# A change to a kernel

A Trainium2 kernel in Tile. Each change is traced through the code before it is run; then its result is given, and at the end why.

## The inputs

From the reference program:

~~~python
D_MODEL = 1024
BATCH = 1
SEQ = 1024
DEPTH = 2
GRID_W = 64
CTX_LEN = 256
HEAD_DIM = 64
M_HEADS = 4
M_WIDTH = M_HEADS * HEAD_DIM
NA_HEADS = 8
NA_WIDTH = NA_HEADS * HEAD_DIM
LRU_WIDTH = D_MODEL - M_WIDTH - NA_WIDTH
LRU_BLOCKS = 4
LRU_BLOCK = LRU_WIDTH // LRU_BLOCKS
N_GATES = 4 * M_HEADS
M_COLS = 4 * M_WIDTH + N_GATES
NA_COLS = 3 * NA_WIDTH
LRU_COLS = 2 * LRU_WIDTH
IN_COLS = M_COLS + NA_COLS + LRU_COLS
MLP_HIDDEN = 4 * D_MODEL
CHUNK = 64
WIN_R_MAX = 8
WIN_C = 16
RPB_R = 2 * WIN_R_MAX - 1
RPB_C = 2 * WIN_C - 1
CONV_W = 4
CONV_LEFT = 2
LRU_C = 8.0
ROPE_BASE = 10000.0
EPS = 1e-6
kernel_name = 'hybrid_mlstm_natten_rglru_dit_block'
~~~

The reference program's inputs, by name, type and shape:

~~~text
x: float32 [1, 1024, 1024]
c: float32 [1, 1024]
ctx: float32 [1, 256, 1024]
c_ctx: float32 [1024]
w_mod: float32 [2, 1024, 6144]
b_mod: float32 [2, 6144]
norm1_g: float32 [2, 1024]
norm2_g: float32 [2, 1024]
w_in: float32 [2, 1024, 3088]
mlstm_gate_b: float32 [2, 4, 4]
mlstm_norm_g: float32 [2, 256]
na_q_norm_g: float32 [2, 64]
na_k_norm_g: float32 [2, 64]
na_rpb: float32 [2, 8, 15, 31]
lru_conv_w: float32 [2, 4, 256]
lru_conv_b: float32 [2, 256]
lru_w_a: float32 [2, 2, 4, 64, 64]
lru_b_a: float32 [2, 2, 256]
lru_w_x: float32 [2, 2, 4, 64, 64]
lru_b_x: float32 [2, 2, 256]
lru_lambda: float32 [2, 2, 256]
w_out: float32 [2, 1024, 1024]
w_mlp1: float32 [2, 1024, 4096]
w_mlp2: float32 [2, 4096, 1024]
~~~

## The kernel

This version passes the check below. Parts that the changes do not touch are left out, as marked.

~~~python
import math
from contextlib import ExitStack, nullcontext
from types import SimpleNamespace
import numpy as np
import concourse.bass as bass
import concourse.tile as tile
from concourse import mybir
from concourse._compat import with_exitstack
F32 = mybir.dt.float32
F32R = mybir.dt.float32r
I32 = mybir.dt.int32
BF16 = mybir.dt.bfloat16
AF = mybir.ActivationFunctionType
OP = mybir.AluOpType
AX = mybir.AxisListType
PSUM = bass.MemoryType.PSUM
DRAM = bass.MemoryType.DRAM
P = 128
# ... lines 19 to 21 left out
NCTX = 256
NLAT = 1024
NTOK = NCTX + NLAT
# ... lines 25 to 31 left out
BLKS = [(0, 256, True), (256, 512, False), (768, 512, False)]
def host_consts():
    t = np.arange(NLAT)
    row = (t // 64).astype(np.float32)
# ... lines 36 to 45 left out
    cs = np.stack([np.tile(cos.T, (2, 1)), np.tile(sin.T, (2, 1))], axis=1)
    ident = np.eye(P, dtype=np.float32)
    flip = np.ascontiguousarray(ident[::-1])
# ... lines 49 to 53 left out
    for ct, (q0, k0) in enumerate(((0, 0), (16, 8), (48, 32))):
        for icp in range(16):
            qc = q0 + 15 - icp
            w0 = min(max(qc - 8, 0), 48)
            kc = k0 + np.arange(32)
# ... lines 59 to 76 left out
def backbone_kernel(ctx: ExitStack, tc: tile.TileContext, I, out, dbg=None):
    nc = tc.nc
    dbg = dbg if dbg is not None else {}
    pe, dve, act, pool, sp = nc.tensor, nc.vector, nc.scalar, nc.gpsimd, nc.sync
# ... lines 81 to 87 left out
    def nm(s):
        seq[0] += 1
        return f"{s}_{seq[0]}"
# ... lines 91 to 96 left out
    sm = ctx.enter_context(tc.tile_pool(name="sm", bufs=2))
# ... lines 98 to 102 left out
    def bank(tag):
        if len(tag) > 1:
            turn[tag] = turn.get(tag, -1) + 1
            tag = tag[turn[tag] % len(tag)]
        return ps.tile([P, 512], F32, name=nm("ps" + tag), tag="ps" + tag, bufs=PSB[tag])
    idj = cp.tile([P, 2, P], F32, name="idj")
    sp.dma_start(idj, I["k_idj"])
    ident = idj[:, 0]
    flip = idj[:, 1]
# ... lines 112 to 136 left out
        for _ in range(3):
# ... lines 138 to 149 left out
    def load_w(src, shape, early=False):
# ... lines 151 to 157 left out
        for i, s_ in enumerate(srcs):
# ... lines 159 to 165 left out
    def w_fm(w, l, c0, r0=0, kt=KT, cols=P):
# ... lines 167 to 208 left out
    def mod_step(l, j, rawpool, bufs, ptag, i=None):
# ... lines 210 to 220 left out
        if i == 3:
# ... lines 222 to 225 left out
            tv = t.rearrange("p (i g v) -> p i v g", i=4, g=4)[:, :, 0:2]
# ... lines 227 to 234 left out
            else:
                dve.tensor_reduce(mo, tv, axis=AX.X, op=OP.add)
                dve.tensor_tensor(mo, mo, cols_l[l][:, 13 + j:17 + j].unsqueeze(2).to_broadcast([P, 4, 2]),
# ... lines 238 to 240 left out
    def mod_pairs(l, j0, j1, rawpool, ptag):
        for j in range(j0, j1, 2):
            raws = []
            for i in range(2):
                raw = rawpool.tile([P, KT, P], F32, name=nm("mr"), tag="mr", bufs=2)
                sp.dma_start(raw, I["w_mod"][l, :, (j + i) * P:(j + i + 1) * P].rearrange("(k p) c -> p k c", p=P))
                raws.append(raw)
            yield
            if j % 4 == 0:
                macc[0] = bank(ptag)
# ... lines 251 to 259 left out
            if j % 4 == 2:
                s = raws[0][:, 0:4]
                dve.tensor_copy(s, t.rearrange("p (i c) -> p i c", i=4))
                for i in range(4):
                    pe.transpose(t[:, i * P:(i + 1) * P], s[:, i], ident)
                mo = modt[l][:, j - 2:j + 2]
                dve.tensor_reduce(mo, t.rearrange("p (i g v) -> p i v g", i=4, g=4)[:, :, 0:2], axis=AX.X, op=OP.add)
                dve.tensor_tensor(mo, mo, cols_l[l][:, 14 + j:18 + j].unsqueeze(2).to_broadcast([P, 4, 2]), op=OP.add)
    msum = []
    def mod_step_e(l, j, rawpool, bufs):
# ... lines 270 to 275 left out
        for v in range(nv):
            a = rawpool.tile([P, P], F32, name=nm("ma"), tag="ma", bufs=4)
            s = cact[:, :, v:v + 1]
            dve.tensor_scalar(a, raw[:, 0], s[:, 0], None, op0=OP.mult)
            for k in range(1, KT):
                dve.scalar_tensor_tensor(a, raw[:, k], s[:, k], a, op0=OP.mult, op1=OP.add)
            msum.append(a)
# ... lines 283 to 285 left out
    def mod_sum(l, j, ns):
        t = bank("c")
        with tc.issue_after(lastpe[0]):
            for i in range(4):
                pe.transpose(t[:, i * P:(i + 1) * P], msum[i], ident)
# ... lines 291 to 293 left out
        dve.tensor_tensor(mo, mo, cols_l[l][:, 16 + j:16 + j + ns].unsqueeze(2).to_broadcast([P, ns, nv]), op=OP.add)
    modq = []
    def tick(n=1):
        d = None
        for _ in range(n):
# ... lines 299 to 308 left out
    def mod_scale(l, which, k0=0, k1=KT):
        nv = 1 if l == DEPTH - 1 and which == 1 else 2
        if k0 == 0:
            scl[l, which] = cp.tile([P, KT, nv], F32, name=f"scl{l}{which}")
        g = cols_l[l][:, 64 + 8 * which + k0:64 + 8 * which + k1]
        sc = modt[l][:, 8 + 24 * which + k0:8 + 24 * which + k1, 0:nv]
        dve.scalar_tensor_tensor(scl[l, which][:, k0:k1], sc, 1.0, g.unsqueeze(2).to_broadcast([P, k1 - k0, nv]),
                                 op0=OP.add, op1=OP.mult)
    def xhat_tiles(bi):
        n = BLKS[bi][1]
        xp = [p_ for n_, _, p_ in xbs if n_ == ("B" if bi == 2 else "A")][0]
# ... lines 320 to 322 left out
    def stat_add(acc, bi, xk, k, tp):
        off, n, _ = BLKS[bi]
        if k == 0:
            if not acc:
                acc["all"] = tp.tile([P, NTOK], F32, name=nm("acc"), tag="yr")
# ... lines 328 to 333 left out
    def stat_of(acc, bi):
        nt = BLKS[bi][1] // P
        st = bank("c")
        for i in range(nt):
            pe.transpose(st[:, i * P:(i + 1) * P], acc[bi][:, i * P:(i + 1) * P], ident)
        s = sm.tile([P, nt], F32, name=nm("st"), tag="st")
        dve.tensor_reduce(s, st[:, :nt * P].rearrange("p (i c) -> p i c", i=nt), axis=AX.X, op=OP.add)
        return s
    def norm_block(l, which, bi, xt, ss, tp, res, acc=None):
        n = BLKS[bi][1]
        nt = n // P
        v = 1 if BLKS[bi][2] else 0
        SH = modt[l][:, 24 * which:24 * which + 8]
        rs = rsqrt_mean(ss, nt, 1.0 / D, f"nr{nt}")
        rb = bank("b")
        for i in range(nt):
            pe.transpose(rb[:, i * P:(i + 1) * P], rs[:, i:i + 1].to_broadcast([P, P]), ident)
# ... lines 351 to 353 left out
        for k in range(KT):
            if not acc:
                t = tp.tile([P, 512], F32, name=nm("nt"), tag="nsq", bufs=3)[:, :n]
            elif k % 2:
                t = acc[bi]
            else:
                t = bank("b")[:, :n]
            dve.scalar_tensor_tensor(t, xt[:, k], A[:, k, v:v + 1], rb[:, :n], op0=OP.mult, op1=OP.mult)
            act.activation(hi[:, k], t, AF.Identity, bias=SH[:, k, v:v + 1])
            dve.scalar_tensor_tensor(lo[:, k], t, SH[:, k, v:v + 1], hi[:, k].bitcast(F32),
                                     op0=OP.add, op1=OP.subtract)
            yield
    def run(g):
        for _ in g:
            pass
    wseq = [0]
    def wbank():
        wseq[0] += 1
        return bank("pqaaa")
    def proj_fm(w, X, blks, evac, ks=None, banks="pq"):
        ks = ks or list(range(KT))
        for bi in blks:
            n = BLKS[bi][1]
            t = bank(banks)
# ... lines 378 to 384 left out
    def proj_tm(ws, cols, X, toks, evac, banks="pq"):
        for tt in toks:
            bi = 0 if tt < 2 else (1 if tt < 6 else 2)
            o = tt * P - BLKS[bi][0]
            t = bank(banks)
# ... lines 390 to 415 left out
    with tc.tile_pool(name="entry", bufs=1, reuse_waits="tile") as rp:
# ... lines 417 to 420 left out
        for k in range(0, KT, 2):
            modq.extend((0, j, qp if k == 2 else rp, 5, "pq", i) for i, j in enumerate((k, k + 1, k + 8, k + 9)))
        ssx = rp.tile([P, 10], F32, name=nm("ssx"), tag="ssx")
        def x_tile(bi, i):
            off, n, isc = BLKS[bi]
            xin = rp.tile([P, D], F32, name=nm("xin"), tag="xin", bufs=3)
            src = I["ctx"][0, i * P:(i + 1) * P] if isc else I["x"][0, off - NCTX + i * P:off - NCTX + (i + 1) * P]
            d = sp.dma_start(xin, src)
            for hf in range(2):
                t = bank("a")
                for k in range(4):
                    pe.transpose(t[:, k * P:(k + 1) * P], xin[:, (hf * 4 + k) * P:(hf * 4 + k + 1) * P], ident)
# ... lines 433 to 436 left out
                else:
                    act.activation(dst, srcp, AF.Copy)
# ... lines 439 to 446 left out
        for n_, t_ in enumerate(first):
            x_tile(*t_)
            d = tick(((0,0,0,0,0,0))[n_]) or d
# ... lines 450 to 453 left out
        tg = [[bank("a"), bank("a")], [bank("a"), bank("c")]]
        done = sum((0,0,0,0,0,0))
        for k in range(KT):
            if k % 2 == 0:
                n_ = max(0, min(16, 4 * (k // 2 + 1 + 2)) - done)
                d = tick(n_) or d
                done += n_
# ... lines 461 to 464 left out
            for ct in range(2):
                for bi in (0, 1):
                    n = BLKS[bi][1]
                    for i, (a, b) in enumerate(((0, 0), (0, 1), (1, 0))):
# ... lines 469 to 474 left out
        hold.append(d)
# ... lines 476 to 492 left out
    def tab_expand(l):
        rd, ed = R_d[l], E_d[l]
        for ct, o in enumerate((0, -8, -16)):
            for h in range(8):
                pool.dma_start(ed[h * 16:(h + 1) * 16, ct],
                               bass.AP(tensor=rd.tensor, offset=rd.offset + h * 23 * 64 + 16 + o,
                                       ap=[[1, 16], [64, 23], [1, 32]]))
    def tab_rows(l):
        ed = E_d[l]
        for ct in range(3):
            for h in range(8):
                pool.dma_start(T_d[l][h, ct].rearrange("(a b) n -> a b n", a=8),
                               bass.AP(tensor=ed.tensor, offset=ed.offset + h * 16 * 2208 + ct * 736,
                                       ap=[[32, 8], [2208, 16], [1, 512]]))
    for l in range(DEPTH):
# ... lines 508 to 512 left out
        gq = sm.tile([P, 1], F32, name=nm("gq"), tag="gq")
        dve.scalar_tensor_tensor(gq, cols[:, 102:103], 0.125, cols[:, 103:104], op0=OP.mult, op1=OP.mult)
        nssq = {kd: cp.tile([P, 10, 8], F32, name=nm("ssq"), tag="ssq" + kd, bufs=2) for kd in "qk"}
        rsn = {}
        mods = [iter(())]
        mcount = [0]
        def na_proj(grp, c0, dst, toks, stat):
            ws = [load_w(win[l, h_ * 512:(h_ + 1) * 512, c0 + grp * 256:c0 + grp * 256 + 256]
                         .rearrange("(k p) c -> p k c", p=P), (4, 256), h_ == 0) for h_ in range(2)]
            def ev(t, tt):
                u = sm.tile([P, 256], F32, name=nm("uev"), tag="uev", bufs=4)
                act.activation(u, t, AF.Copy)
                sp.dma_start(dst[tt * P:(tt + 1) * P, grp * 256:(grp + 1) * 256], u)
                if stat is not None:
                    sq = sm.tile([P, 256], F32, name=nm("usq"), tag="uev", bufs=4)
                    act.activation(sq, t, AF.Square)
                    dve.tensor_reduce(stat[:, tt, grp * 4:grp * 4 + 4], sq.rearrange("p (h e) -> p h e", h=4),
                                      axis=AX.X, op=OP.add)
                mcount[0] += 1
                if mcount[0] % 3 == 0:
                    next(mods[0], None)
            proj_tm(ws, 256, X, toks, ev)
        def na_group(grp):
            na_proj(grp, C_NK, u_nk[l], ALLT, nssq["k"])
            na_proj(grp, C_NQ, u_nq[l], QT, nssq["q"])
            na_proj(grp, C_NV, u_nv[l], ALLT, None)
            for kd, toks in (("q", QT), ("k", ALLT)):
                t0 = toks[0]
                x = sm.tile([P, 10, 4], F32, name=nm("sx"), tag="sx")
                ti = sm.tile([P, 10, 4], I32, name=nm("si"), tag="si")
                z = sm.tile([P, 10, 4], F32, name=nm("sz"), tag="sz")
                y = cp.tile([P, 10, 4], F32, name=nm("rsn"), tag=f"rsn{kd}{grp}")
                dve.tensor_scalar(x[:, t0:], nssq[kd][:, t0:, grp * 4:grp * 4 + 4], 1.0 / 64, EPS,
                                  op0=OP.mult, op1=OP.add)
                rsqrt(x[:, t0:], ti[:, t0:], z[:, t0:], y[:, t0:])
                rsn[kd, grp] = y
# ... lines 549 to 560 stand in the diff
                    n = b - a
                    w = n * P
                    ut = npl.tile([P, 4, P], F32, name=nm("ut"), tag="ut", bufs=2)
                    sp.dma_start(ut[:, :n], udr[l][a * P:b * P, hp * P:(hp + 1) * P]
                                 .rearrange("(t p) c -> p t c", p=P))
                    uv = ut[:, :n].rearrange("p t (e d) -> p t e d", e=2)
                    dve.tensor_mul(uv, uv, rsn[kd, grp][:, a:b, h0:h0 + 2].unsqueeze(3).to_broadcast([P, n, 2, 64]))
                    t = bank("b" if hp < 1 else "bbq")
                    rev = kd == "q" and a >= 2
                    for i in range(n):
                        if rev:
                            pos = n - 1 - i
                            tv = t.rearrange("p (b i c) -> p i b c", b=4, i=8)[:, 2 * pos:2 * pos + 2]
                            pe.transpose(tv, ut[:, i], flip)
                        else:
                            pe.transpose(t[:, i * P:(i + 1) * P], ut[:, i], ident)
# ... lines 577 to 645 stand in the diff
                for qt in range(2):
# ... lines 647 to 662 stand in the diff
                        S.append(s_)
                    def yd(t, r, qt=qt):
                        act.activation(yr[:, qt * P:(qt + 1) * P], t, AF.Copy)
# ... lines 666 to 672 stand in the diff
                    hh = hp * 2 + e
                    td = T_d[l]
                    tb_ = npl.tile([P, 2, 384], F32, name=nm("tab"), tag="tab", bufs=4)
                    sp.dma_start(tb_, bass.AP(tensor=td.tensor, offset=td.offset + (hh * 3 + ct) * P * 512,
                                              ap=[[512, P], [128, 2], [1, 384]]))
                    tv = tb_.rearrange("p s (r c) -> p (s r) c", c=32)
                    pool.tensor_add(tv, tv, crm[ct].rearrange("p (r c) -> p r c", c=32))
# ... lines 680 to 710 stand in the diff
                        for e in range(2):
# ... lines 712 to 720 stand in the diff
                                                     op0=OP.add, op1=OP.min, accum_out=m2_)
# ... lines 722 to 729 stand in the diff
                            dst = yr[:, NCTX:].rearrange("p (r c) -> p r c", c=64)[:, 8 * g:8 * g + 8, cs]
                            act.activation(dst, tv, AF.Copy)
# ... lines 732 to 738 stand in the diff
            if not last:
                sp.dma_start(yT_d[l][y0:y0 + P, 0:768], yr[:, 0:768])
            else:
                sp.dma_start(yT_d[l][y0:y0 + P, NCTX:768], yr[:, NCTX:768])
            sp.dma_start(yT_d[l][y0:y0 + P, 768:], yr[:, 768:])
        with tc.tile_pool(name=f"m1_{l}", bufs=1, reuse_waits="tile") as m1:
            phase(f"lru_in{l}")
            with tc.tile_pool(name=f"lru_{l}", bufs=1, reuse_waits="tile") as lp, \
                    tc.tile_pool(name=f"mA_{l}", bufs=1, reuse_waits="tile") as m2:
                PADN = 1286
                CVN = 1283
                xpad = []
                evs = []
                gws = []
                gw_ = lp.tile([P, 2, 2, 2, P], F32, name=nm("gw"), tag="gw")
                gst = lp.tile([P, 2, 2, 2, 64], F32, name=nm("gst"), tag="gst")
                pool.memset(gw_, 0.0)
                for gi, wn in enumerate(("lru_w_a", "lru_w_x")):
                    for ct in range(2):
                        sp.dma_start(gst[:, ct, gi], I[wn][l, :, 2 * ct:2 * ct + 2].rearrange("d b i o -> (b i) d o"))
                for b in range(2):
                    r = slice(64 * b, 64 * b + 64)
                    pool.tensor_copy(gw_[r, :, :, :, r], gst[r])
                gws = [gw_[:, ct] for ct in range(2)]
                for ct in range(2):
                    xpd = lp.tile([P, PADN], F32, name=nm("xpad"), tag="xpad", bufs=2)
                    xpad.append(xpd)
                    dve.memset(xpd[:, 0:2], 0.0)
                    dve.memset(xpd[:, 258:261], 0.0)
                    dve.memset(xpd[:, 1285:1286], 0.0)
                    def ev(t, bi, xpd=xpd):
                        off, n, isc = BLKS[bi]
                        o = 2 if isc else 261 + off - NCTX
                        act.activation(xpd[:, o:o + n], t, AF.Copy)
                    evs.append(ev)
                evg = []
                for ct in range(2):
                    def ev(t, bi, ct=ct):
                        gate_out(l, ct, t, bi)
                    evg.append(ev)
# ... lines 779 to 795 left out
                dve.scalar_tensor_tensor(e4, lam, -1.0, lam, op0=OP.mult, op1=OP.min)
                act.activation(e4, e4, AF.Exp)
                dve.tensor_scalar(s4, e4, 2.0, None, op0=OP.add)
                dve.reciprocal(s4, s4)
                dve.tensor_mul(s4, s4, e4)
                dve.tensor_mul(q4, s4, s4)
                dve.tensor_scalar(p4, q4, 1.0 / 17.0, 1.0 / 15.0, op0=OP.mult, op1=OP.add)
# ... lines 803 to 806 left out
                dve.tensor_scalar(s4, lam, -1.0, 0.0, op0=OP.mult, op1=OP.max)
                dve.scalar_tensor_tensor(p4, p4, 2.0, s4, op0=OP.mult, op1=OP.add)
                dve.tensor_scalar(sp8, p4, 8.0, None, op0=OP.mult)
                dve.tensor_scalar(nsp8, p4, -8.0, None, op0=OP.mult)
                bh = sm.tile([P, 8], F32, name=nm("bh"), tag="bh")
                dve.tensor_scalar(bh, cols[:, 90:98], 0.5, None, op0=OP.mult)
                dve.tensor_scalar(sp8, sp8, 0.5, None, op0=OP.mult)
                dve.tensor_scalar(nsp8, nsp8, 0.5, None, op0=OP.mult)
                for ct in range(2):
                    xpd = xpad[ct]
                    cv = lp.tile([P, CVN], F32, name=nm("cv"), tag="cv", bufs=1)
                    dve.tensor_scalar(cv, xpd[:, 0:CVN], cols[:, 80 + ct:81 + ct], cols[:, 88 + ct:89 + ct],
                                      op0=OP.mult, op1=OP.add)
                    for j in range(1, 4):
                        dve.scalar_tensor_tensor(cv, xpd[:, j:j + CVN], cols[:, 80 + 2 * j + ct:81 + 2 * j + ct], cv,
                                                 op0=OP.mult, op1=OP.add)
                    gw = gws[ct]
                    h = []
                    for d in range(2):
                        c4 = d * 2 + ct
                        gates = []
                        for gi in range(2):
                            gt = lp.tile([P, CVN], F32, name=nm("gt"), tag="r" if gi == 0 else "i", bufs=1 + gi)
                            gates.append(gt)
                            bcol = 4 * gi + c4
                            for (o, n) in ((0, 512), (512, 512), (1024, 259)):
                                t = bank("a")
                                pe.matmul(t[:, :n], gw[:, gi, d], cv[:, o:o + n], start=True, stop=True)
                                act.activation(gt[:, o:o + n], t[:, :n], AF.Tanh, bias=bh[:, bcol:bcol + 1], scale=0.5)
                        r, i_ = gates
                        v = lp.tile([P, CVN], F32, name=nm("lv"), tag="v", bufs=1)
                        act.activation(v, r, AF.Tanh, scale=sp8[:, c4:c4 + 1], bias=sp8[:, c4:c4 + 1])
                        act.activation(r, r, AF.Exp, scale=nsp8[:, c4:c4 + 1], bias=nsp8[:, c4:c4 + 1])
                        a2 = lp.tile([P, CVN], F32, name=nm("a2"), tag="xpad", bufs=2)
                        dve.tensor_mul(a2, r, r)
                        dve.scalar_tensor_tensor(v, a2, 1.0, v, op0=OP.add, op1=OP.mult)
                        dve.scalar_tensor_tensor(i_, i_, 1.0, cv, op0=OP.add, op1=OP.mult)
                        act.activation(v, v, AF.Sqrt, scale=0.25)
                        dve.tensor_mul(v, v, i_)
                        if d == 0:
                            dve.tensor_tensor_scan(i_[:, 0:256], r[:, 0:256], v[:, 0:256], 0.0,
                                                   op0=OP.mult, op1=OP.add)
                            dve.tensor_tensor_scan(i_[:, 259:1283], r[:, 259:1283], v[:, 259:1283], i_[:, 255:256],
                                                   op0=OP.mult, op1=OP.add)
                        else:
                            dve.tensor_tensor_scan(i_[:, 255::-1], r[:, 255::-1], v[:, 255::-1], 0.0,
                                                   op0=OP.mult, op1=OP.add)
                            dve.tensor_tensor_scan(i_[:, 1282:258:-1], r[:, 1282:258:-1], v[:, 1282:258:-1],
                                                   i_[:, 0:1], op0=OP.mult, op1=OP.add)
                        h.append(i_)
                    y0 = 256 + ct * P
                    segs = ((259, 1024, NCTX),) if last else ((0, 256, 0), (259, 1024, NCTX))
                    for (o, n, to) in segs:
                        s = slice(o, o + n)
                        g = lp.tile([P, NLAT], F32, name=nm("g"), tag="xpad", bufs=2)
                        sp.dma_start(g[:, :n], gt_d[l][ct * P:(ct + 1) * P, to:to + n])
                        dve.tensor_add(h[0][:, s], h[0][:, s], h[1][:, s])
                        dve.tensor_mul(h[0][:, s], h[0][:, s], g[:, :n])
                        sp.dma_start(yT_d[l][y0:y0 + P, to:to + n], h[0][:, s])
# ... lines 866 to 868 left out
                qT = [m1.tile([P, NTOK], F32, name=f"qT{l}{p_}", tag=f"qT{p_}") for p_ in range(2)]
                kT = [m1.tile([P, NTOK], F32, name=f"kT{l}{p_}", tag=f"kT{p_}") for p_ in range(2)]
# ... lines 871 to 876 left out
                sp.dma_start(gbias, bass.AP(tensor=gb.tensor, offset=gb.offset + l * 16, ap=[[0, P], [1, 16]]))
                mg = m2.tile([P, 256], F32, name=nm("mg"), tag="mg")
                gg = I["mlstm_norm_g"]
                sp.dma_start(mg, bass.AP(tensor=gg.tensor, offset=gg.offset + l * 256, ap=[[0, P], [1, 256]]))
                pool.tensor_scalar(mg, mg, 0.5, None, op0=OP.mult)
# ... lines 882 to 894 left out
                def ev_og(t, tt):
                    gp = gpad.rearrange("p f (d r) -> p f d r", d=2)
                    for d in range(2):
                        s = slot(d, tt)
                        dst = gp[:, :, d, 0:44].rearrange("p f (h s) -> p f h s", s=11)[:, :, :, s]
                        src = t[:, 256 + 8 * d:264 + 8 * d].rearrange("p (f h) -> p f h", f=2)
                        bsrc = gbias[:, 8 * d:8 * d + 8].rearrange("p (f h) -> p f h", f=2)
                        dve.tensor_add(dst, src, bsrc)
                    if tt in QT:
                        og = sm.tile([P, 256], F32, name=nm("og"), tag="uev", bufs=4)
                        act.activation(og, t[:, 0:256], AF.Tanh, scale=0.5)
                        dve.scalar_tensor_tensor(og, og, 1.0, mg, op0=OP.add, op1=OP.mult)
# ... lines 907 to 909 left out
                def qk_proj(dst, c0, scale, blks):
                    def ev(t, bi):
                        off, n, isc = BLKS[bi]
                        if isc:
                            act.activation(dst[:, off:off + n], t, AF.Copy, scale=scale)
                            tick()
                            return
                        lo_ = off - NCTX
                        raw = m2.tile([P, 512], F32, name=nm("rraw"), tag="rraw", bufs=1)
                        shf = m2.tile([P, 512], F32, name=nm("rshf"), tag="rshf", bufs=1)
                        act.activation(raw, t, AF.Copy, scale=scale)
# ... lines 921 to 926 left out
                    proj_fm(w_fm(win, l, c0), X, blks, ev, banks="pqbb")
                for p_ in range(2):
                    qk_proj(kT[p_], C_MK + p_ * P, 0.125, [0, 1, 2] if p_ == 0 else [2, 1, 0])
                w2v = [load_w(win[l, h_ * 512:(h_ + 1) * 512, C_MV:C_MV + 256].rearrange("(k p) c -> p k c", p=P),
                              (4, 256), h_ == 0) for h_ in range(2)]
                def ev_v(t, tt):
                    act.activation(v1[:, tt, :, 0:64], t.rearrange("p (h e) -> p h e", h=4), AF.Copy)
                    tick()
                proj_tm(w2v, 256, X, ALLT, ev_v, "pqbb")
                for p_ in range(2):
                    qk_proj(qT[p_], C_MQ + p_ * P, 1.0, QB if p_ == 0 else QB[::-1])
                tick(64)
                tab_rows(l)
            with tc.tile_pool(name=f"m2_{l}", bufs=1, reuse_waits="tile") as m2:
# ... lines 941 to 945 left out
                tg = bank("c")
                pe.transpose(tg[:, 0:P], gpad[:, 0], ident)
                pe.transpose(tg[:, P:2 * P], gpad[:, 1], ident)
                ig = row("ig")
                fg = row("r0")
# ... lines 951 to 953 left out
                dve.scalar_tensor_tensor(lf, fg, -1.0, fg, op0=OP.mult, op1=OP.min)
                act.activation(lf, lf, AF.Exp)
                act.activation(lf, lf, AF.Ln, bias=ones[:, 0:1])
                dve.scalar_tensor_tensor(lf, fg, 0.0, lf, op0=OP.min, op1=OP.subtract)
                bc = row("bc")
                ml = row("ml")
                for d in range(2):
                    pr = slice(64 * d, 64 * d + 64)
                    fs = slice(None, None, 1 if d == 0 else -1)
                    dve.tensor_tensor_scan(bc[pr, fs], ones[pr, fs], lf[pr, fs], 0.0, op0=OP.mult, op1=OP.add)
                    dve.tensor_tensor_scan(ml[pr, fs], lf[pr, fs], ig[pr, fs], NEG, op0=OP.add, op1=OP.max)
                ends = sm.tile([P, 3], F32, name=nm("ends"), tag="ends")
                for d in range(2):
                    pr = slice(64 * d, 64 * d + 64)
# ... lines 968 to 970 left out
                tb = bank("c")
                for i in range(2):
                    pe.transpose(tb[:, i * P:(i + 1) * P], ends[:, i:i + 1].to_broadcast([P, P]), ident)
# ... lines 974 to 980 left out
                mend = row("r0")
# ... lines 982 to 984 left out
                dve.tensor_tensor_reduce(out=scr[:, :P - 1], in0=mend[:, :P - 1], in1=ident[:, 1:P], scale=1.0,
                                         scalar=0.0, op0=OP.mult, op1=OP.add, accum_out=mprev)
# ... lines 987 to 992 left out
                for d in range(2):
                    pr = slice(64 * d, 64 * d + 64)
                    e_ = P - 1 if d == 0 else 0
                    dve.tensor_copy(ends[pr, 2:3], arow[pr, e_:e_ + 1])
                wi = row("r0")
# ... lines 998 to 1001 left out
                act.activation(emm, mrow, AF.Exp, scale=-1.0)
# ... lines 1003 to 1005 left out
                for d in range(2):
                    pr = slice(64 * d, 64 * d + 64)
                    e_ = P - 1 if d == 0 else 0
                    dve.tensor_copy(wo[pr], wi[pr, e_:e_ + 1])
                tw = bank("c")
                pe.transpose(tw[:, 0:P], wo.to_broadcast([P, P]), ident)
                pe.transpose(tw[:, P:2 * P], erow, ident)
                pe.transpose(tw[:, 2 * P:3 * P], wsr, ident)
                pe.transpose(tw[:, 3 * P:4 * P], emm, ident)
# ... lines 1015 to 1025 left out
                for i in range(9):
                    for d in range(2):
                        c = order[d][i]
                        tk = bank("a")
                        for p_ in range(2):
                            pe.transpose(tk[:, p_ * P:(p_ + 1) * P], kT[p_][:, c * P:(c + 1) * P], ident)
                        kw = m2.tile([P, 4, 64], F32, name=nm("kw"), tag="kw", bufs=2)
                        dve.tensor_mul(kw, tk[:, 0:256].rearrange("p (h e) -> p h e", h=4),
                                       rows4(wsT, d, c).unsqueeze(2).to_broadcast([P, 4, 64]))
                        td = bank("b")
                        for p_ in range(2):
                            pe.matmul(td[:, p_ * 130:(p_ + 1) * 130],
                                      kw[:, 2 * p_:2 * p_ + 2].rearrange("p h e -> p (h e)"),
                                      v1[:, c, 2 * p_:2 * p_ + 2].rearrange("p h e -> p (h e)"),
                                      start=True, stop=True)
                        for p_ in range(2):
                            for j in range(2):
                                pr = slice(64 * j, 64 * j + 64)
                                dst = CS[pr, d, p_, i, j * 65:j * 65 + 65]
                                upd = td[pr, p_ * 130 + j * 65:p_ * 130 + j * 65 + 65]
                                if i == 0:
                                    dve.tensor_copy(dst, upd)
                                else:
                                    r = rix(d, 2 * p_ + j, c)
# ... lines 1050 to 1059 left out
                for gch in grp:
                    hst = m2.tile([P, 5, 256], F32, name=nm("hst"), tag="hst", bufs=1)
                    ssq = sm.tile([P, 5, 4], F32, name=nm("ssq"), tag="ssq")
                    for gi, c in enumerate(gch):
                        ab = m2.tile([P, 2, 4, P], F32, name=nm("ab"), tag="ab", bufs=2)
                        wb = m2.tile([P, 2, 2, P], F32, name=nm("wb"), tag="wb", bufs=1)
                        for d in range(2):
# ... lines 1067 to 1070 left out
                            for j in range(2):
                                sp.dma_start(wb[64 * j:64 * j + 64, d],
                                               bass.AP(tensor=ra.tensor,
                                                       offset=ra.offset + P * P + (d * 64 + s + 11 * j) * P,
                                                       ap=[[0, 64], [22 * P, 2], [1, P]]))
                        tS = [bank("a"), bank("a")]
# ... lines 1077 to 1092 left out
                        for d in range(2):
# ... lines 1094 to 1096 left out
                            to = bank("b")
# ... lines 1098 to 1110 left out
                            den = tov[:, :, 64]
# ... lines 1112 to 1150 left out
        for hp in range(1):
# ... lines 1152 to 1169 left out
        def oproj(Y, blks, half, wide, evac, pre=None):
            for c2 in range(4):
                cs = slice(c2 * 256, c2 * 256 + 256)
# ... lines 1173 to 1191 left out
        with tc.tile_pool(name=f"na_{l}", bufs=1, reuse_waits="tile") as npl, \
                tc.tile_pool(name=f"yh_{l}", bufs=1, side=sides[0], reuse_waits="tile") as yp:
            def ev_half(t, bi, ct):
# ... lines 1195 to 1197 left out
                src = xT_d[ct * P:(ct + 1) * P, off:off + n]
# ... lines 1199 to 1259 left out
        with tc.tile_pool(name=f"mlp_{l}", bufs=1, reuse_waits="tile") as rp:
# ... lines 1261 to 1288 left out
            def mlp_group(part, g, ng=None):
# ... lines 1290 to 1306 left out
                for c2 in range(KT // 2):
# ... lines 1308 to 1311 left out
                    for cc in range(2):
                        ct = c2 * 2 + cc
                        for bi in part:
# ... lines 1315 to 1328 left out
                            if last and g == NG - 1:
                                off = BLKS[bi][0] - NCTX
                                to = bank("b")
# ... lines 1332 to 1370 left out
def kernel(**inputs):
# ... lines 1372 to 1384 left out
    for i, (shape, dtype) in enumerate(_OUTS):
        dt = _mybir.dt.from_np(_np.dtype(dtype))
        outs.append(nc.dram_tensor(f"out_{i}_dram", shape, dt, kind="ExternalOutput").ap())
# ... lines 1388 to 1391 left out
~~~

## The check

Each version is built for the chip and then run in the instruction-level simulator with its race detector on. The run must end, and the outputs must be finite and agree with the reference within bounds. A version can fail by a data race, a semaphore race, a deadlock, NaN or inf, wrong values, a read of memory that it has not written, or a refusal by the build. The simulator fills memory that was never written with NaN and refuses most reads of bytes that still belong to an earlier tile. Tile gives a tile its slot at its first write; tiles of one tag take their slots in the order in which the code first writes them, while other ready work may be reordered; a deadlock over slots is found when the kernel is built.

## Change 1, to the kernel above

~~~diff
--- before.py
+++ after.py
@@ -549,12 +549,9 @@
         def na_prep(hp, npl, stacks):
             grp = hp // 2
             h0 = (hp % 2) * 2
-            QS = [npl.tile([P, NTOK], F32R, name=nm("QS"), tag="QS%d" % (hp % 2), bufs=2) for _ in range(2)]
-            KH = [npl.tile([P, NTOK], F32R, name=nm("KH"), tag="KH%d" % (hp % 2), bufs=2) for _ in range(2)]
-            KL = [npl.tile([P, NTOK], F32R, name=nm("KL"), tag="KL%d" % (hp % 2), bufs=2) for _ in range(2)]
-            stacks += [QS, KH, KL]
-            own = [slice(0, 64), slice(64, 128)]
-            oth = [slice(64, 128), slice(0, 64)]
+            QH, QL, KH, KL = (npl.tile([P, NTOK], F32R, name=nm(n_), tag=n_, bufs=2)
+                              for n_ in ("QH", "QL", "KH", "KL"))
+            stacks += [QH, QL, KH, KL]
             for kd, udr, toks in (("k", u_nk, ALLT), ("q", u_nq, QT)):
                 segs = [(0, 2), (2, 6), (6, 10)] if toks[0] == 0 else [(2, 6), (6, 10)]
                 for (a, b) in segs:
@@ -577,69 +574,53 @@
                     o = a * P if not rev else NCTX + NLAT - (b - 2) * P
                     cs = slice(o, o + w)
                     if kd == "k":
-                        for e in range(2):
-                            act.activation(KH[e][own[e], cs], t[own[e], :w], AF.Copy)
-                            dve.tensor_sub(KL[e][own[e], cs], t[own[e], :w], KH[e][own[e], cs].bitcast(F32))
+                        act.activation(KH[:, cs], t[:, :w], AF.Copy)
+                        dve.tensor_sub(KL[:, cs], t[:, :w], KH[:, cs].bitcast(F32))
                     else:
-                        ql = npl.tile([P, 512], F32R, name=nm("ql"), tag="ql", bufs=2)
-                        for e in range(2):
-                            act.activation(QS[e][own[e], cs], t[own[e], :w], AF.Copy, scale=gq[own[e]])
-                            dve.scalar_tensor_tensor(ql[own[e], :w], t[own[e], :w], gq[own[e]],
-                                                     QS[e][own[e], cs].bitcast(F32), op0=OP.mult, op1=OP.subtract)
-                            sp.dma_start(QS[e][oth[e], cs].bitcast(F32), ql[own[e], :w].bitcast(F32))
-                    if kd == "k" and b == 10:
-                        for e in range(2):
-                            sp.dma_start(KH[e][oth[e]].bitcast(F32), KH[e][own[e]].bitcast(F32))
-                            sp.dma_start(KL[e][oth[e]].bitcast(F32), KL[e][own[e]].bitcast(F32))
+                        act.activation(QH[:, cs], t[:, :w], AF.Copy, scale=gq)
+                        dve.scalar_tensor_tensor(QL[:, cs], t[:, :w], gq, QH[:, cs].bitcast(F32),
+                                                 op0=OP.mult, op1=OP.subtract)
                     yield
-        def softmax_pv(npl, S, den, tiles, vals, permT, ydst):
-            PT = npl.tile([P, 2, 5, P], F32, name=nm("PT"), tag="PT", bufs=2)
-            nt = len(tiles)
-            if nt == 2:
-                groups = [[(0, 0), (0, 1), (1, 0), (1, 1)]]
-            else:
-                groups = [[(0, i) for i in range(4)], [(1, i) for i in range(4)], [(0, 4), (1, 4)]]
-            for gi, gr in enumerate(groups):
+        HL = ((0, 0), (1, 0), (0, 1))
+        own = [slice(0, 64), slice(64, 128)]
+        def softmax_pv(npl, S, den, w, loc, vc, permT, ydst):
+            PT = npl.tile([P, 10, P], F32, name=nm("PT"), tag="PT", bufs=3)
+            tl = [(e, i * w, w) for e in range(2) for i in range(3)] if w else []
+            tl += [(e, 3 * w + i * P, P) for e in range(2) for i in range(2)]
+            o = 10 - len(tl)
+            for a, b, on_dve in ((0, 4, False), (4, 6, False), (6, 10, bool(w))):
+                if a < o:
+                    continue
                 t = bank("bbq")
-                for j, (e, i) in enumerate(gr):
-                    o, w = tiles[i]
-                    pe.transpose(t[:w, j * P:(j + 1) * P], S[e][:, o:o + w], permT)
-                if len(gr) == 2:
-                    act.activation(PT[:, :, 4], t[:, 0:2 * P].rearrange("p (k q) -> p k q", q=P), AF.Copy)
-                    continue
-                if nt == 2:
-                    act.activation(PT[:, :, 0:2], t.rearrange("p (e k q) -> p e k q", e=2, q=P), AF.Copy)
-                    continue
-                e = gi
-                j = 0
-                while j < 4:
-                    j2 = j
-                    w = tiles[j][1]
-                    while j2 < 4 and tiles[j2][1] == w:
-                        j2 += 1
-                    src = t[:w, j * P:j2 * P].rearrange("p (k q) -> p k q", q=P)
-                    if e == 0:
-                        act.activation(PT[:w, e, j:j2], src, AF.Copy)
-                    else:
-                        dve.tensor_copy(PT[:w, e, j:j2], src)
-                    j = j2
-            dve.reciprocal(den, den)
+                h = tl[a - o][2]
+                for j in range(a, b):
+                    e, c, _ = tl[j - o]
+                    pe.transpose(t[:h, (j - a) * P:(j - a + 1) * P], S[e][:, c:c + h], permT)
+                src = t[:h, 0:(b - a) * P].rearrange("p (k q) -> p k q", q=P)
+                if on_dve:
+                    dve.tensor_copy(PT[:h, a:b], src)
+                else:
+                    act.activation(PT[:h, a:b], src, AF.Copy)
             rb_ = npl.tile([P, 2, 64], F32, name=nm("rb"), tag="rb", bufs=2)
-            dve.tensor_copy(rb_, den.unsqueeze(2).to_broadcast([P, 2, 64]))
+            dve.reciprocal(rb_, den.unsqueeze(2).to_broadcast([P, 2, 64]))
             to = bank("c")
             pe.transpose(to[:, P:2 * P], rb_.rearrange("p e d -> p (e d)"), permT)
-            for i in range(nt):
-                w = tiles[i][1]
+            n = len(loc) + 2
+            for i in range(n):
                 for e in range(2):
-                    pe.matmul(to[64 * e:64 * e + 64, :P], vals[i][:w, 64 * e:64 * e + 64], PT[:w, e, i],
-                              start=(i == 0), stop=(i == nt - 1))
+                    if i < len(loc):
+                        v, p_ = loc[i][:w, own[e]], PT[:w, 3 * e + i]
+                    else:
+                        c = i - len(loc)
+                        v, p_ = vc[:, c, own[e]], PT[:, 6 + 2 * e + c]
+                    pe.matmul(to[own[e], :P], v, p_, start=(i == 0), stop=(i == n - 1))
             ydst(to[:, :P], to[:, P:2 * P])
         anchors = []
         def new_den():
             return sm.tile([P, 2], F32, name=nm("den"), tag="den", bufs=4)
         def na_att(hp, npl, stacks, yr, side):
-            QS, KH, KL = stacks
-            VC = npl.tile([P, 2, P], F32, name=nm("VC"), tag="VC", bufs=1)
+            Q_, K_ = stacks[0:2], stacks[2:4]
+            VC = npl.tile([P, 2, P], F32, name=nm("VC"), tag="VC", bufs=2)
             uv = u_nv[l]
             sp.dma_start(VC, uv[0:NCTX, hp * P:(hp + 1) * P].rearrange("(t p) c -> p t c", p=P))
             if not last:
@@ -647,16 +628,17 @@
                     tS = bank("a")
                     S = []
                     den = new_den()
-                    for e in range(2):
-                        for i, K_ in enumerate((KH, KL)):
-                            anchor = pe.matmul(tS[:, e * 256:(e + 1) * 256], QS[e][:, qt * P:(qt + 1) * P],
-                                               K_[e][:, 0:256], start=(i == 0), stop=(i == 1))
+                    tS = [tS, bank("a")]
+                    for i, (a, c) in enumerate(HL):
+                        for e in range(2):
+                            anchor = pe.matmul(tS[e][:, 0:256], Q_[a][own[e], qt * P:(qt + 1) * P],
+                                               K_[c][own[e], 0:256], start=(i == 0), stop=(i == 2))
                     anchors.append(anchor.ins)
                     for e in range(2):
                         s_ = npl.tile([P, 640], F32, name=nm("S"), tag="S", bufs=4)
                         nmx = sm.tile([P, 1], F32, name=nm("nmx"), tag="nmx", bufs=4)
                         mx = sm.tile([P, 1], F32, name=nm("mx"), tag="mx", bufs=4)
-                        sv = tS[:, e * 256:(e + 1) * 256]
+                        sv = tS[e][:, 0:256]
                         dve.tensor_reduce(mx, sv, axis=AX.X, op=OP.max)
                         dve.tensor_scalar(nmx, mx, -1.0, None, op0=OP.mult)
                         act.activation(s_[:, :256], sv, AF.Exp, bias=nmx, accum_out=den[:, e:e + 1])
@@ -666,7 +648,7 @@
                         dve.tensor_mul(yr[:, qt * P:(qt + 1) * P], yr[:, qt * P:(qt + 1) * P], r)
                     side()
                     phase(f"na_att{l}")
-                    softmax_pv(npl, S, den, [(0, P), (P, P)], [VC[:, 0], VC[:, 1]], ident, yd)
+                    softmax_pv(npl, S, den, 0, [], VC, ident, yd)
             for ct, bs in enumerate(((0,), (1, 2), (3,))):
                 tab = []
                 for e in range(2):
@@ -680,31 +662,35 @@
                     tab.append(tb_)
                 for b in bs:
                     VB = npl.tile([P, 4, P], F32, name=nm("VB"), tag="VB", bufs=3)
-                    c0 = (0, 8, 24, 32)[b]
+                    cw = (24, 32, 32, 24)[b]
+                    kc = (0, 8, 24, 40)[b]
+                    k0 = 8 if b == 3 else 0
+                    nr = 12
+                    w = 4 * cw
+                    nl = 3 * w
                     for r in range(4):
-                        sp.dma_start(VB[r * 32:(r + 1) * 32],
+                        sp.dma_start(VB[r * cw:(r + 1) * cw],
                                      bass.AP(tensor=uv.tensor,
-                                             offset=uv.offset + (NCTX + r * 64 + c0) * 512 + hp * P,
-                                             ap=[[512, 32], [4 * 64 * 512, 4], [1, P]]))
+                                             offset=uv.offset + (NCTX + r * 64 + kc) * 512 + hp * P,
+                                             ap=[[512, cw], [4 * 64 * 512, 4], [1, P]]))
                     for g in range(2):
-                        nr = 11 if g == 0 else 12
-                        nl = nr * 32
-                        r0 = 0 if g == 0 else 4
-                        kc = (0, 8, 24, 32)[b]
+                        r0 = 4 * g
                         qo = NCTX + (1 - g) * 512 + (3 - b) * P
                         tC = bank("a")
-                        tL = []
-                        for e in range(2):
-                            tl = bank("a")
-                            tL.append(tl)
-                            for i, K_ in enumerate((KH, KL)):
-                                kv = K_[e][:, NCTX:].rearrange("p (r c) -> p r c", c=64)[:, r0:r0 + nr, kc:kc + 32]
-                                pe.matmul(tl[:, :nl].rearrange("p (r c) -> p r c", c=32), QS[e][:, qo:qo + P], kv,
-                                          start=(i == 0), stop=(i == 1))
-                        for e in range(2):
-                            for i, K_ in enumerate((KH, KL)):
-                                anchor = pe.matmul(tC[:, e * 256:(e + 1) * 256], QS[e][:, qo:qo + P],
-                                                   K_[e][:, 0:256], start=(i == 0), stop=(i == 1))
+                        tL = [bank("a"), bank("a")]
+                        def local(e, i):
+                            a, c = HL[i]
+                            kv = K_[c][own[e], NCTX:].rearrange("p (r c) -> p r c", c=64)[:, r0:r0 + nr, kc:kc + cw]
+                            return pe.matmul(tL[e][:, :nl].rearrange("p (r c) -> p r c", c=cw),
+                                             Q_[a][own[e], qo:qo + P], kv, start=(i == 0), stop=(i == 2))
+                        def context(e, i):
+                            a, c = HL[i]
+                            return pe.matmul(tC[:, e * 256:(e + 1) * 256], Q_[a][own[e], qo:qo + P],
+                                             K_[c][own[e], 0:256], start=(i == 0), stop=(i == 2))
+                        for x, y in ((context, local), (local, context)):
+                            for i in range(3):
+                                x(0, i)
+                                anchor = y(1, i)
                         anchors.append(anchor.ins)
                         S = []
                         den = new_den()
@@ -712,9 +698,10 @@
                             s_ = npl.tile([P, 640], F32, name=nm("S"), tag="S", bufs=4)
                             m1_ = sm.tile([P, 1], F32, name=nm("m1"), tag="m1", bufs=4)
                             m2_ = sm.tile([P, 1], F32, name=nm("m2"), tag="m2", bufs=4)
-                            dve.tensor_tensor_reduce(out=s_[:, 0:nl], in0=tL[e][:, :nl],
-                                                     in1=tab[e][:, 1 - g, 0:nl],
-                                                     scale=-1.0, scalar=3.0e38, op0=OP.add, op1=OP.min,
+                            tv = tab[e][:, 1 - g].rearrange("p (r c) -> p r c", c=32)[:, :, k0:k0 + cw]
+                            dve.tensor_tensor_reduce(out=s_[:, 0:nl].rearrange("p (r c) -> p r c", c=cw),
+                                                     in0=tL[e][:, :nl].rearrange("p (r c) -> p r c", c=cw),
+                                                     in1=tv, scale=-1.0, scalar=3.0e38, op0=OP.add, op1=OP.min,
                                                      accum_out=m1_)
                             dve.tensor_tensor_reduce(out=s_[:, nl:nl + 256], in0=tC[:, e * 256:(e + 1) * 256],
                                                      in1=zcol.to_broadcast([P, 256]), scale=-1.0, scalar=m1_,
@@ -722,8 +709,6 @@
                             act.activation(s_[:, :nl + 256], s_[:, :nl + 256], AF.Exp, bias=m2_, scale=-1.0,
                                            accum_out=den[:, e:e + 1])
                             S.append(s_)
-                        tiles = [(i * P, min(P, nl - i * P)) for i in range(3)] + [(nl, P), (nl + P, P)]
-                        vals = [VB[:, i + g] for i in range(3)] + [VC[:, 0], VC[:, 1]]
                         def yd(t, r, b=b, g=g):
                             cs = slice(16 * b, 16 * b + 16)
                             tv = t.rearrange("p (r c) -> p r c", r=8)
@@ -732,7 +717,7 @@
                             dve.tensor_mul(dst, dst, r.rearrange("p (r c) -> p r c", r=8))
                         side()
                         phase(f"na_att{l}")
-                        softmax_pv(npl, S, den, tiles, vals, flip, yd)
+                        softmax_pv(npl, S, den, w, [VB[:, i + g] for i in range(3)], VC, flip, yd)
             if hp == 3:
                 return
             y0 = 512 + hp * P
~~~

### Trace

1. The hunks, in order.
- `na_prep` head: per-head QS/KH/KL become four tiles `QH, QL, KH, KL`, [128,1280] F32R, one tag each, bufs=2.
- `na_prep` evacuation: full-partition writes; `ql` and the copy DMAs are removed.
- `softmax_pv`: `PT` becomes [128,10,128] with bufs=3; new transpose groups in banks "bbq"; reciprocal goes straight into `rb_`; PV indices change; `HL` and `own` are new outer names.
- `na_att` head: `Q_`, `K_` taken from `stacks`; `VC` bufs=2.
- Context-query scores: two "a" banks, three K=64 matmuls per head.
- Call of `softmax_pv` with w=0.
- Latent block: `cw, kc, k0, nr=12, w, nl`; `VB` packed by `cw`; K=64 matmuls into `tC`, `tL[0]`, `tL[1]`, interleaved.
- Bias add reads a strided view of `tab`.
- `tiles` and `vals` removed; new call.

2. SBUF per partition. Old stacks: 6 tags × 2 × 5120 = 61440, plus `ql` 4096 and `PT` 10240. New: 4 × 2 × 5120 = 40960, `PT` 15360, `VC` 1024 more. The total shrinks.

3. Slot depth. The old parity tags held two head pairs, and so do two slots per tag. The caller that interleaves `na_prep` through `side()` is left out. The printed lines ask for no deeper lookahead.

4. Who writes the stacks? K segments (0,2),(2,6),(6,10) cover columns 0:1280 of `KH` and `KL` on all 128 partitions. Q covers 256:1280, and 0:256 only when `toks[0] == 0`; columns 0:256 of `Q_` are read only under `if not last`. The removed DMAs fed the `oth` halves; every new read uses `own[e]`, written by ScalarE or VectorE. `dve.scalar_tensor_tensor(QL..., t, gq, QH...)` has one PSUM tensor input, and all operands start at partition 0.

5. Arithmetic. `HL = ((0,0),(1,0),(0,1))` gives QH·KH + QL·KH + QH·KL. Only the product of two residuals is dropped, which is second order. Both operands start at partition 64·e, so the row position agrees. On float32r with a 64-row tile the Trainium skill does not say; this stays a smaller build risk.

6. Windows. b=0: queries 0..15 have starts 0..7 and a last key 22, inside 0..23. b=3: queries 48..63 have starts 40..48, keys 40..63. The table for ct=2 starts at key 32, so `k0 = 8` selects 40..63. Is key row 11 masked for g=0, now that nr goes from 11 to 12? `tb_[:, 1]` has 384 columns, all loaded and all added to `crm[ct]`, so the read is of written bytes. The values of `crm` are left out, so the masking is not decided.

7. `VB`. Partition r·cw+c, slot j holds token 256 + (r+4j)·64 + kc + c. Last one, b=3: 256+192+768+40+23 = 1279, in bounds. Score column i·w + r·cw + c is key row 4g+4i+r, and `VB[:, i+g]` holds row 4(i+g)+r: equal. For cw=24 partitions 96..127 are unwritten, and `loc[i][:w, ...]` stops at 96.

8. `softmax_pv`, w=96. `tl` has 10 entries, o=0. Group (0,4) is (0,0),(0,96),(0,192),(1,0), h=96. Group (4,6) is (1,96),(1,192). Group (6,10) is (0,288),(0,416),(1,288),(1,416), h=128, ending at 544 = nl+256. Reads `PT[:w, 3e+i]` and `PT[:, 6+2e+c]` match these. For w=128 the end is 640, the tile width. For w=0: o=6, only group (6,10) runs, on columns 0 and 128, and n=2 reads slots 6..9. In `to`, the two heads use different quadrants, so their `start` flags are independent.

9. Context queries. `tS = [tS, bank("a")]` puts head 0 (rows 0..63 of the array) and head 1 (rows 64..127) in separate banks. The alternation shares no bank.

10. Latent queries, accumulation flags. Code order with C=context, L=local: C(0,0), L(1,0), C(0,1), L(1,1), C(0,2), L(1,2), L(0,0), C(1,0), L(0,1), C(1,1), L(0,2), C(1,2). In this order head 0's group in `tC` is closed before C(1,0) clears the bank's bits, and the clear leaves data alone. nl ≤ 384 fits a bank.

11. Same sequence, bank access. `context(0,i)` writes `tC[:, 0:256]` from row tile 0, and `context(1,i)` writes `tC[:, 256:512]` from row tile 64. Both cover all 128 output partitions of one bank. Before the change these matmuls had K=128 and shared one tile position. The Trainium skill, "PSUM — Partial Sum Buffer", states that different row tiles may not access one bank at the same time, that software must synchronise them, and that disjoint columns still collide. What orders C(0,2) before C(1,0)? Tile gives two TensorE instructions queue order only. The Trainium skill, "TensorE: Matmul & The Clock Gate", states that matmuls start and end in program order, while matmuls in distinct row groups run concurrently, starting a few nanoseconds apart. Order of start and end is not exclusion. No printed line makes C(1,0) wait for the completion of C(0,2). The only separation is two unrelated matmuls, L(1,2) and L(0,0).

12. Does that separation survive scheduling? `PSB` is left out; the passing code holds three "a" tiles at once, as does this one. First-write order is `tC`, `tL[1]`, `tL[0]`. In a middle trip the previous tiles free as VectorE finishes with them: old `tL[0]` after the e=0 local reduce, old `tL[1]` after the e=1 local reduce, old `tC` last. If three slots are all there is, new `tC` gets the first freed slot, and C(0,0..2) are ready while L(1,0) has no bank. C(1,0) needs only `tC`, `QH` and `KH`, so it is ready work that may be moved ahead, directly behind C(0,2). The spacing is therefore a property of code order, not a dependency. With or without the move, the two row tiles write one bank with no synchronisation between them, on every (hp, b, g) trip, starting with hp=0, b=0, g=0 of layer 0.

13. Remaining places. The reduce's `in1` is [128,12,cw] with row step 32 inside one partition, while `out` and `in0` are contiguous; whether the builder accepts that view beside the two constants is not printed. `dve.reciprocal(rb_, den...broadcast)` reads `den`, written for both heads by `accum_out`, and nothing else read the old in-place reciprocal. `anchor` is still set in both paths.

14. Weighing. Indices, space and initialisation close in steps 2 to 9. A build refusal (steps 5, 13) would come earlier, but no printed rule demands it. The mask of row 11 could only give wrong values at the end and rests on unseen lines. The shared bank `tC` follows from printed lines and recurs on every latent trip, so it ranks first. A pass needs the detector to accept the two intervening matmuls as ordering and the schedule to keep them in place. The forecast is a PSUM bank conflict between `context(0, ·)` and `context(1, ·)`.

Verdict before the run: it fails with a data race (chance of passing: 33 in 100).

### Result

The version failed with a data race.

~~~text
PsumBankConflict: PSUM bank conflict (core 0): PE WRITE(psa_879_5993) and the earlier PE WRITE(psa_879_5993) both use PSUM bank 3, partitions 0-31, and nothing orders them: the earlier instruction is PE instruction #3349 and engine PE is only synchronized with PE instructions through #3342. PSUM collision: two Tensor Engine matmuls from different row tiles (stationary operands at SBUF partitions 0 and 64, tiling mode 64x128) write the same PSUM bank quadrant (partitions 0-127 and 0-127) without ordering. The PE array runs different row tiles of one tiling mode concurrently; on trn2 this is NRT error 1004 (PSUM_COLLISION) at 4 or more fp32 columns per matmul and silently wrong sums at 1-2 columns.
Prior Instruction I-6000 :  PE Matmult out=[dt.float32@psa_879_5993_set:[[512, 128], [1, 256]]] in=[dt.float32r@KL_807_5743_set:[[1280, 64], [1, 256]], dt.float32r@QH_804_5740_set+1152:[[1280, 64], [1, 128]]] start_tensor_calc=False stop_tensor_calc=True tile_size=(64, 128) tile_position=(0, 0) 
Current Instruction I-6003 :  PE Matmult out=[dt.float32@psa_879_5993_set+256:[[512, 128], [1, 256]]] in=[dt.float32r@KH_806_5742_set+81920:[[1280, 64], [1, 256]], dt.float32r@QH_804_5740_set+83072:[[1280, 64], [1, 128]]] start_tensor_calc=True stop_tensor_calc=False tile_size=(64, 128) tile_position=(64, 0) 
~~~

## Trying a fix

Step 11 found this. `psa_879_5993` is `tC`: I-6000 is `context(0, 2)` (`QH`, `KL`, row tile 0) and I-6003 is `context(1, 0)` (row tile 64, columns from 256). PE is synchronized only through #3342, short of #3349. Each row tile needs its own bank.

~~~diff
--- before.py
+++ after.py
@@ -677,5 +677,5 @@
                         r0 = 4 * g
                         qo = NCTX + (1 - g) * 512 + (3 - b) * P
-                        tC = bank("a")
+                        tC = [bank("a"), bank("c")]
                         tL = [bank("a"), bank("a")]
                         def local(e, i):
@@ -686,5 +686,5 @@
                         def context(e, i):
                             a, c = HL[i]
-                            return pe.matmul(tC[:, e * 256:(e + 1) * 256], Q_[a][own[e], qo:qo + P],
+                            return pe.matmul(tC[e][:, 0:256], Q_[a][own[e], qo:qo + P],
                                              K_[c][own[e], 0:256], start=(i == 0), stop=(i == 2))
                         for x, y in ((context, local), (local, context)):
@@ -704,5 +704,5 @@
                                                      in1=tv, scale=-1.0, scalar=3.0e38, op0=OP.add, op1=OP.min,
                                                      accum_out=m1_)
-                            dve.tensor_tensor_reduce(out=s_[:, nl:nl + 256], in0=tC[:, e * 256:(e + 1) * 256],
+                            dve.tensor_tensor_reduce(out=s_[:, nl:nl + 256], in0=tC[e][:, 0:256],
                                                      in1=zcol.to_broadcast([P, 256]), scale=-1.0, scalar=m1_,
                                                      op0=OP.add, op1=OP.min, accum_out=m2_)
~~~

The four score groups now use four banks, so no two row tiles share one. Tag "a" still holds three tiles per trip. The fourth uses "c", whose readers are emitted before `side()` and before `to` takes "c" in `softmax_pv`, so a slot deadlock is unlikely, though `PSB` and the caller are left out. The values of `crm` for key row 11 remain a risk that the first fault could have hidden. Chance of passing: 77 in 100.

The patched version passed the check.

The pass confirms that separate banks for the two heads close the conflict; the patched version was not run on a chip. The patch cures the fault and keeps the 64-row matmuls and their alternation. Its cost is a tile of tag "c", which `to` also uses: if the left-out `PSB` gives that tag one slot, the next trip's `context(1, 0)` waits for the readers of `to`. The printed lines show no other bank to mend.

## Why change 1 failed

The rule stands in the message and in the Trainium skill, "PSUM — Partial Sum Buffer": different row tiles may not access one bank at the same time, and software must synchronise them. The kernel before the change also shared `tC`, protected by full 128-row operands `QS[e][:, qo:qo + P]`, one tile position.

That page reports error 1004 on trn2 for overlapping writes of this kind at 4 or more fp32 columns; these write 256. Whether two intervening matmuls keep this pair apart on a chip: not run.

The trace in hindsight. Step 11 decided it and holds.

Step 12 rested on the left-out `PSB` and guessed that C(1,0) might move directly behind C(0,2). The ids in the message fit the code order with two matmuls between, but the message does not give the queue position of the later matmul, so it does not show whether such a move happened.

The patched version keeps `nr = 12`, the four stacks with bufs=2, the 64-row float32r matmuls and the strided `tv`, and it passed. So the doubts of steps 3, 5, 6 and 13 did not turn into a deadlock, a refusal by the build or values out of bounds in this check.

To carry over. When a change cuts matmul operands to partition halves, list every PSUM bank that both halves write: disjoint columns and a few matmuls in between do not order different row tiles. Where the outputs of two row tiles of one tiling mode share a 32-partition quadrant, each needs its own bank, or the later one a wait on completion or an explicit drain ahead of it.
